# A change to a kernel

A Trainium2 kernel in Tile for eight cores. Each change is traced through the code before it is run; then its result is given, and at the end why.

## The inputs

From the reference program:

~~~python
D_MODEL = 1024
BATCH = 1
SEQ = 1024
DEPTH = 2
HEAD_DIM = 64
GROUP_WIDTH = D_MODEL // 4
MIX_WIDTH = 4 * GROUP_WIDTH
ML_HEADS = GROUP_WIDTH // HEAD_DIM
ML_CHUNK = 64
POOL_WINDOWS = (2, 4, 8, 16)
POOL_GROUPS = len(POOL_WINDOWS)
POOL_CH = GROUP_WIDTH // POOL_GROUPS
DIFF_HEADS = GROUP_WIDTH // HEAD_DIM
DIFF_QK_DIM = HEAD_DIM // 2
GQA_Q_HEADS = GROUP_WIDTH // HEAD_DIM
GQA_KV_HEADS = GQA_Q_HEADS // 2
GQA_GROUP = GQA_Q_HEADS // GQA_KV_HEADS
GRID_W = 64
ROPE_THETA = 10000.0
Q_BLOCK = 128
MEM_LEN = 256
CROSS_HEADS = 4
CROSS_HEAD_DIM = D_MODEL // CROSS_HEADS
D_FF = 256 * math.ceil(8 * D_MODEL / 3 / 256)
CONV_W = 3
EPS = 1e-6
IN_SIZES = (GROUP_WIDTH, GROUP_WIDTH, GROUP_WIDTH, GROUP_WIDTH, 4 * ML_HEADS,
            GROUP_WIDTH,
            DIFF_HEADS * 2 * DIFF_QK_DIM, DIFF_HEADS * 2 * DIFF_QK_DIM, DIFF_HEADS * HEAD_DIM,
            GQA_Q_HEADS * HEAD_DIM, GQA_KV_HEADS * HEAD_DIM, GQA_KV_HEADS * HEAD_DIM)
D_IN = sum(IN_SIZES)
~~~

The reference program's inputs, by name, type and shape, before any split over the cores:

~~~text
x: bfloat16 [1, 1024, 1024]
mem: bfloat16 [1, 256, 1024]
norm_mix: bfloat16 [2, 1024]
w_in: bfloat16 [2, 1024, 2576]
ml_bias_i: bfloat16 [2, 2, 4]
ml_bias_f: bfloat16 [2, 2, 4]
ml_norm: bfloat16 [2, 256]
pool_w: bfloat16 [2, 4, 64, 64]
pool_scale: bfloat16 [2, 256]
diff_qnorm: bfloat16 [2, 32]
diff_knorm: bfloat16 [2, 32]
diff_lambda: bfloat16 [2, 4, 32]
diff_subnorm: bfloat16 [2, 64]
gqa_qnorm: bfloat16 [2, 64]
gqa_knorm: bfloat16 [2, 64]
w_out: bfloat16 [2, 1024, 1024]
norm_cross: bfloat16 [2, 1024]
norm_mem: bfloat16 [2, 1024]
w_cq: bfloat16 [2, 1024, 1024]
w_ckv: bfloat16 [2, 1024, 2048]
cross_qnorm: bfloat16 [2, 256]
cross_knorm: bfloat16 [2, 256]
w_co: bfloat16 [2, 1024, 1024]
norm_ffn: bfloat16 [2, 1024]
w_ffn_in: bfloat16 [2, 1024, 5632]
ffn_conv: bfloat16 [2, 3, 2816]
ffn_conv_b: bfloat16 [2, 2816]
w_ffn_out: bfloat16 [2, 2816, 1024]
~~~

## The kernel

This version passes the check below. Parts that the changes do not touch are left out, as marked.

~~~python
import math
import numpy as np
import ml_dtypes
import concourse.bass as bass
from concourse import mybir
AF = mybir.ActivationFunctionType
OP = mybir.AluOpType
AX = mybir.AxisListType
BF = mybir.dt.bfloat16
F32 = mybir.dt.float32
HF = mybir.dt.float16
GROUPS = [list(range(8))]
ALL = ("core_a", "core_b", "hbm")
D = 1024
# ... lines 15 to 19 left out
NR = 3
# ... lines 21 to 26 left out
def _tables():
# ... lines 28 to 63 left out
    E = np.zeros((128, 4, 16), np.float32)
# ... lines 65 to 86 left out
def kernel(tc, ins, outs):
# ... lines 88 to 92 left out
    with tc.tile_pool(name="cst", bufs=1) as cst, \
            tc.tile_pool(name="wts", bufs=1) as wts, \
            tc.tile_pool(name="act", bufs=1) as act, \
            tc.tile_pool(name="wk", bufs=1) as wk, \
            tc.tile_pool(name="ps", bufs=1, space=bass.MemoryType.PSUM) as psp:
        def P_(tag):
            shp = {"big": [128, 1024], "mid": [128, 512]}[tag]
            return psp.tile(shp, F32, name="p_" + tag, tag=tag, bufs=3 if tag == "big" else 2)
        def PT():
            return psp.tile([128, 1024], HF, name="p_tp", tag="mid", bufs=2)
# ... lines 103 to 108 left out
        idh = cst.tile([128, 128], HF, name="idh")
        dma(out=idh[:], in_=t_ih[:, :])
        gmix = cst.tile([128, D], BF, name="gmix")
# ... lines 112 to 114 left out
        def win_load(l):
# ... lines 116 to 127 left out
            E = tl["e"]
            nc.sync.dma_start(out=E[:, :, 0:256], in_=w[:, :, 0:256])
            nc.sync.dma_start(out=E[:, :, 256:512], in_=w[:, :, 768:1024])
            F = tl["f"]
            nc.sync.dma_start(out=F[:], in_=w[:, :, 1040:1296])
            return A, B, C, Dq, E, F
# ... lines 134 to 156 left out
        mb = [wk.tile([128, D], BF, name="memraw", tag="e", bufs=4) for _ in range(2)]
# ... lines 158 to 160 left out
        for l in range(2):
            wkv.append(wts.tile([128, 8, 256], BF, name="wkv", tag=("r0", "r1")[l]))
            src = ins["w_ckv"][l].rearrange("(a p) n -> p a n", p=128)
            for j in range(2):
                dma(out=wkv[l][:, :, j * 128:(j + 1) * 128], in_=src[:, :, bass.ds(pid * 128 + j * 1024, 128)])
# ... lines 166 to 203 left out
        def late_cols():
            pt = psp.tile([128, 1024], BF, name="p_st", tag="mid", bufs=2)
            nc.tensor.transpose(pt[:, 0:128], stg[:], idb[:])
            nc.vector.tensor_copy(cols[:], pt[:, 0:128])
        def late_ccol():
            for l in range(2):
                pt = psp.tile([128, 1024], BF, name="p_st", tag="mid", bufs=2)
                nc.tensor.transpose(pt[:, 0:88], stc[l][:], idb[0:88, 0:88])
                nc.vector.tensor_copy(ccol[:, l, :], pt[:, 0:88])
        def col(nm, k):
            return cols[:, rows[nm] + k:rows[nm] + k + 1]
        def rsqrt(dst, src, scale):
            n = dst.shape[0]
            nc.scalar.activation(dst, src, AF.Ln, bias=epst[0:n, :], scale=scale)
# ... lines 218 to 227 stand in the diff
            nc.vector.tensor_scalar(h[:], x[:], rs[:], None, OP.mult)
            p = PT()
            for a in range(8):
                nc.tensor.transpose(p[:, a * 128:(a + 1) * 128], h[:, a * 128:(a + 1) * 128], idh[:])
# ... lines 232 to 237 left out
        def rope_gains(l):
            nc.vector.tensor_tensor(out=GC[:, l, :], in0=gb[:, l, :], in1=rope[:, 0:192], op=OP.mult)
            gv = gb[:, l, :].rearrange("p (a b c) -> p a b c", a=6, b=2)
            sv = rope[:, 192:384].rearrange("p (a b c) -> p a b c", a=6, b=2)
            ov = GS[:, l, :].rearrange("p (a b c) -> p a b c", a=6, b=2)
            for b in range(2):
                nc.vector.tensor_tensor(out=ov[:, :, b, :], in0=gv[:, :, 1 - b, :], in1=sv[:, :, b, :], op=OP.mult)
            for t in (GC, GS):
                nc.vector.tensor_scalar(t[:, l, 0:32], t[:, l, 0:32], 32.0 ** -0.5, None, OP.mult)
                nc.vector.tensor_scalar(t[:, l, 64:128], t[:, l, 64:128], 0.125, None, OP.mult)
        rope_gains(0)
        lam = cst.tile([128, 2], F32, name="lam")
        LAM0 = [0.8 - 0.6 * math.exp(-0.3 * l) for l in range(2)]
        def late_lam():
            lt = wk.tile([128, 4, 32], F32, name="lt", tag="xn", bufs=2)
            dv = dlm[:].rearrange("p l (a b d) -> p (l a) b d", a=2, b=2)
            nc.vector.tensor_tensor(out=lt[:], in0=dv[:, :, 0, :], in1=dv[:, :, 1, :], op=OP.mult)
            ls = wk.tile([128, 4], F32, name="ls")
            nc.vector.tensor_reduce(out=ls[:], in_=lt[:], axis=AX.X, op=OP.add)
            nc.scalar.activation(ls[:], ls[:], AF.Exp)
            lsv = ls[:].rearrange("p (l a) -> p l a", a=2)
            nc.vector.tensor_tensor(out=lam[:], in0=lsv[:, :, 0], in1=lsv[:, :, 1], op=OP.subtract)
            for l in range(2):
                nc.vector.tensor_scalar(lam[:, l:l + 1], lam[:, l:l + 1], LAM0[l], None, OP.add)
        biasf = cst.tile([128, 2, 16], F32, name="biasf")
        nc.vector.tensor_copy(biasf[:], smb[:])
        ksl = act.tile([128, 8, 64], HF, name="ksl")
        qsl = act.tile([128, 4, 256], HF, name="qsl")
        gksl = act.tile([128, 2, 128], HF, name="gksl")
        gqsl = act.tile([128, 4, 2, 128], HF, name="gqsl")
# ... lines 268 to 279 stand in the diff
        glF = act.tile([128, 2, 8], F32, name="glF")
        glB = act.tile([128, 2, 8], F32, name="glB")
        nc.gpsimd.memset(glF[:], 0.0)
# ... lines 283 to 285 left out
        def gather(dst, src, pat="R p f -> S p R f"):
            with tc.collective(replica_groups=GROUPS, shared_outs=[dst], sems=1) as cc:
                (recv,) = cc.sems
                inc = cc.remote_dma_broadcast_einops(dst, src, remote_sem=recv, repeat=pat)
                cc.wait_inc(recv, inc, acquire=[dst])
        def gather2(pairs):
            with tc.collective(replica_groups=GROUPS, shared_outs=[d for d, _ in pairs], sems=1) as cc:
                (recv,) = cc.sems
                inc = 0
                for d, sr in pairs:
                    inc += cc.remote_dma_broadcast_einops(d, sr, remote_sem=recv, repeat="R p f -> S p R f")
                cc.wait_inc(recv, inc, acquire=[d for d, _ in pairs])
        def alltoall(dst, src):
            with tc.collective(replica_groups=GROUPS, shared_outs=[dst], sems=1) as cc:
                (recv,) = cc.sems
                inc = cc.remote_dma_broadcast_einops(dst, src, remote_sem=recv, rearrange="R p S f -> S p R f")
                cc.wait_inc(recv, inc, acquire=[dst])
        def mm8(out, lhs, rhs):
            for a in range(8):
                nc.tensor.matmul(out, lhs(a), rhs(a), start=a == 0, stop=a == 7)
        paycs = [act.tile([128, 512], HF, name="payc", tag=f"payc{l}") for l in range(2)]
        def ckv_gather(l):
            t = act.tile([128, 8, 512], HF, name="ckv", tag="ckv")
            gather(t[:], paycs[l][:])
            return t
        def memory_kv():
            memT = wts.tile([128, 8, 256], HF, name="memT", tag="r2")
            for i in range(2):
                junk = wk.tile([128, D], HF, name="junk", tag="yT", bufs=2)
                ss = wk.tile([128, 1], F32, name="ss")
                nc.scalar.activation(junk[:], mb[i][:], AF.Square, accum_out=ss[:])
                rs = wk.tile([128, 1], F32, name="rs")
                rsqrt(rs[:], ss[:], 1.0 / D)
                mn = wk.tile([128, D], HF, name="mn", tag="hrow", bufs=2)
                nc.vector.tensor_scalar(mn[:], mb[i][:], rs[:], None, OP.mult)
                p = PT()
                for a in range(8):
                    nc.tensor.transpose(p[:, a * 128:(a + 1) * 128], mn[:, a * 128:(a + 1) * 128], idh[:])
                nc.vector.tensor_copy(memT[:, :, i * 128:(i + 1) * 128], p[:].rearrange("p (a t) -> p a t", a=8))
            kn = act.tile([128, 4, 256], F32, name="kn", tag="ckv")
            ssk = act.tile([128, 4], F32, name="ssk")
            for l in range(2):
                mt = act.tile([128, 8, 256], HF, name="mt", tag="ff3")
                r = rows["norm_mem"] + 8 * l
                (nc.gpsimd if l else nc.vector).tensor_tensor(out=mt[:], in0=memT[:], in1=cols[:, r:r + 8].unsqueeze(2).to_broadcast([128, 8, 256]), op=OP.mult)
                for i in range(2):
                    p = P_("mid")
                    mm8(p[:, 0:256], lambda a: mt[:, a, i * 128:(i + 1) * 128], lambda a: wkv[l][:, a, :])
                    nc.vector.tensor_copy(kn[:, l * 2 + i, :], p[:, 0:256])
                    jk = wk.tile([128, 256], HF, name="jk", tag="jk", bufs=2)
                    nc.scalar.activation(jk[:, 0:128], kn[:, l * 2 + i, 0:128], AF.Square, accum_out=ssk[:, l * 2 + i:l * 2 + i + 1])
            ssa = act.tile([128, 8, 4], F32, name="ssa")
            gather(ssa[:], ssk[:])
            sst = wk.tile([128, 4, 8], F32, name="sst")
            nc.vector.tensor_tensor(out=sst[:], in0=ssa[:].rearrange("p r j -> p j r"), in1=Pm.unsqueeze(1).to_broadcast([128, 4, 8]), op=OP.mult)
            rk = wk.tile([128, 4], F32, name="rk")
            nc.vector.tensor_reduce(out=rk[:], in_=sst[:], axis=AX.X, op=OP.add)
            rsqrt(rk[:], rk[:], 1.0 / 256)
            for l in range(2):
                payc = paycs[l]
                knb = wk.tile([128, 2, 128], HF, name="knb")
                p = PT()
                for i in range(2):
                    nc.vector.tensor_scalar(knb[:, i, :], kn[:, l * 2 + i, 0:128], rk[:, l * 2 + i:l * 2 + i + 1], None, OP.mult)
                    nc.tensor.transpose(p[:, i * 128:(i + 1) * 128], knb[:, i, :], idh[:])
                    nc.vector.tensor_copy(payc[:, 256 + i * 128:384 + i * 128], kn[:, l * 2 + i, 128:256])
                nc.vector.tensor_scalar(payc[:, 0:256], p[:, 0:256], col("kn", l), None, OP.mult)
        def norm_rope(parts, l):
            for src, n, wdt, off, dsts, lo in parts:
                G = n // wdt
                xn = wk.tile([128, 256], F32, name="xn", tag="xn", bufs=2)
                nc.scalar.activation(xn[:, 0:n], src, AF.Square)
                ss = wk.tile([128, 8], F32, name="qss", bufs=2)
                nc.vector.tensor_reduce(out=ss[:, 0:G], in_=xn[:, 0:n].rearrange("p (g w) -> p g w", g=G), axis=AX.X, op=OP.add)
                rsqrt(ss[:, 0:G], ss[:, 0:G], 1.0 / wdt)
                xv3 = xn[:, 0:n].rearrange("p (g w) -> p g w", g=G)
                nc.vector.tensor_tensor(out=xv3, in0=src.rearrange("p (g w) -> p g w", g=G), in1=ss[:, 0:G].unsqueeze(2).to_broadcast([128, G, wdt]), op=OP.mult)
                t1 = wk.tile([128, 256], F32, name="t1", tag="t1", bufs=2)
                t2 = wk.tile([128, 256], F32, name="t2", tag="t2", bufs=2)
                k = wdt // 32
                for kk in range(k):
                    xv = xn[:, 0:n].rearrange("p (g k b c) -> p g k b c", g=G, k=k, b=2)[:, :, kk]
                    tv = t2[:, 0:n].rearrange("p (g k b c) -> p g k b c", g=G, k=k, b=2)[:, :, kk]
                    for b in range(2):
                        o = off + kk * 32 + b * 16
                        nc.gpsimd.tensor_tensor(out=tv[:, :, b, :], in0=xv[:, :, 1 - b, :], in1=GS[:, l, o:o + 16].unsqueeze(1).to_broadcast([128, G, 16]), op=OP.mult)
                t1v = t1[:, 0:n].rearrange("p (g w) -> p g w", g=G)
                t2v = t2[:, 0:n].rearrange("p (g w) -> p g w", g=G)
                nc.vector.tensor_tensor(out=t1v, in0=xv3, in1=GC[:, l, off:off + wdt].unsqueeze(1).to_broadcast([128, G, wdt]), op=OP.mult)
                if lo is None and len(dsts) == 1:
                    nc.vector.tensor_tensor(out=dsts[0], in0=t1v, in1=t2v, op=OP.add)
                elif lo is None:
                    m = len(dsts)
                    for j in range(m):
                        a1 = t1[:, 0:n].rearrange("p (g m w) -> p g m w", m=m, w=wdt)[:, :, j, :]
                        a2 = t2[:, 0:n].rearrange("p (g m w) -> p g m w", m=m, w=wdt)[:, :, j, :]
                        nc.vector.tensor_tensor(out=dsts[j], in0=a1, in1=a2, op=OP.add)
                else:
                    nc.vector.tensor_tensor(out=t1v, in0=t1v, in1=t2v, op=OP.add)
                    nc.vector.tensor_copy(dsts[0], t1v)
                    nc.vector.tensor_tensor(out=lo, in0=t1v, in1=dsts[0], op=OP.subtract)
        ckv_next = [None]
        def layer(l, W):
            wA, wB, wC, wD, wE, wF = W
# ... lines 390 to 399 left out
            def ring_load(i):
                t = wts.tile([128, 8, 512], BF, name="ring", tag=RING[i])
                ring[i] = t
                if i < 11:
                    nc.sync.dma_start(out=t[:, :, 0:256], in_=wfi[:, :, i * 256:(i + 1) * 256])
                    nc.sync.dma_start(out=t[:, :, 256:512], in_=wfi[:, :, FF + i * 256:FF + (i + 1) * 256])
                else:
                    n, f0 = divmod(i - 11, 3)
# ... lines 408 to 425 stand in the diff
                p = PT()
                for a in range(8):
                    nc.tensor.transpose(p[:, a * 128:(a + 1) * 128], srcr[:, a * 128:(a + 1) * 128], idh[:])
                nc.vector.tensor_copy(dstT[:].rearrange("p a t -> p (a t)"), p[:])
            lhs = lambda a: hT[:, a, :]
            pAB = P_("big")
            pA, pB = pAB[:, 0:512], pAB[:, 512:1024]
            for a in range(8):
# ... lines 434 to 449 stand in the diff
            p = PT()
            kslf = ksl[:].rearrange("p a b -> p (a b)")
            for h in range(4):
                nc.tensor.transpose(p[:, h * 128:(h + 1) * 128], kslf[:, h * 128:(h + 1) * 128], idh[:])
            nc.scalar.copy(pay2[:, 0:512], p[:, 0:512])
# ... lines 455 to 471 stand in the diff
            nc.scalar.activation(ab[:], ab[:], AF.Exp, scale=-1.0)
            nc.scalar.activation(ab[:], ab[:], AF.Ln, bias=1.0)
            lf = wk.tile([128, 8], F32, name="lf")
            nc.vector.scalar_tensor_tensor(lf[:], lfp, 0.0, ab[:], OP.min, OP.subtract)
            nc.gpsimd.tensor_copy(glF[:, 0, 0:4], gl[:, 0, 0, :])
            nc.gpsimd.tensor_copy(glB[:, 0, 4:8], gl[:, 0, 1, :])
            nc.vector.tensor_copy(glF[:, 1, 0:4], lf[:, 0:4])
            nc.vector.tensor_copy(glB[:, 1, 4:8], lf[:, 4:8])
            pR = P_("mid")
# ... lines 481 to 485 left out
            nc.vector.tensor_tensor_scan(br[:], pR[0:8, 128:256], zer8[:], 0.0, OP.add, OP.add)
            ar = wk.tile([8, 2, 128], F32, name="ar", tag="sf")
            nc.vector.tensor_tensor(out=ar[:, 0, :], in0=pR[0:8, 0:128], in1=br[:], op=OP.subtract)
# ... lines 489 to 495 left out
            nc.scalar.activation(ar[:, 1, :], ar[:, 0, :], AF.Exp, bias=nA[:])
            def back(rowsrc, n, name):
                rv = wk.tile([8, n, 128], F32, name="rv", tag="rv")
                nc.vector.tensor_copy(rv[:], rowsrc[:, :, ::-1])
                pb = P_("mid")
# ... lines 501 to 511 left out
            nc.scalar.copy(vml[:, :, 0:64], pC[:, 256:512].rearrange("p (h e) -> p h e", h=4))
            kw = wk.tile([128, 4, 2, 64], HF, name="kw")
            nc.vector.tensor_tensor(out=kw[:], in0=kml[:].unsqueeze(2).to_broadcast([128, 4, 2, 64]), in1=aw[:, 1, :].rearrange("p (d h) -> p h d", d=2).unsqueeze(3).to_broadcast([128, 4, 2, 64]), op=OP.mult)
            pS = P_("mid")
            for h in range(4):
                nc.tensor.matmul(pS[:, h * 65:(h + 1) * 65], kw[:, h].rearrange("p d e -> p (d e)"), vml[:, h, :], start=True, stop=True)
            nc.scalar.copy(pay3[:, 0:260], pS[:, 0:260])
            dg = wk.tile([8, 2, 8], F32, name="dg")
            nc.vector.tensor_tensor(out=dg[:], in0=idf[0:8, 0:8].unsqueeze(1).to_broadcast([8, 2, 8]), in1=gA[:].unsqueeze(2).to_broadcast([8, 2, 8]), op=OP.mult)
            pG = P_("mid")
            nc.tensor.matmul(pG[:, 0:16], one8[:], dg[:].rearrange("p a b -> p (a b)"), start=True, stop=True)
            nc.vector.tensor_copy(pay3f[:, 146:162], pG[:, 0:16])
            pEF = P_("big")
            pEE, pF = pEF[:, 0:512], pEF[:, 512:768]
            mm8(pF, lhs, lambda a: wF[:, a, :])
            u = wk.tile([128, 256], HF, name="u")
            nc.scalar.copy(u[:], pF)
            pE = P_("mid")
            for g in range(4):
                nc.tensor.matmul(pE[(g % 2) * 64:(g % 2) * 64 + 64, (g // 2) * 16:(g // 2) * 16 + 16], u[:, g * 64:(g + 1) * 64], Aedge[:, g, :], start=True, stop=True)
            nc.vector.tensor_copy(pay3[:, 260:292], pE[:, 0:32])
# ... lines 533 to 545 stand in the diff
                nc.scalar.copy(qd[:, :, d, :], pEE[:, 0:256].rearrange("p (h e) -> p h e", h=4))
            og = wk.tile([128, 256], F32, name="og")
            nc.vector.tensor_scalar(og[:], pEE[:, 256:512], -80.0, None, OP.max)
# ... lines 549 to 565 stand in the diff
            kmf = kml[:].rearrange("p h e -> p (h e)")
            for j in range(2):
                nc.tensor.transpose(p[:, j * 128:(j + 1) * 128], kmf[:, j * 128:(j + 1) * 128], idh[:])
            for h in range(4):
                nc.tensor.transpose(p[:, 256 + h * 128:384 + h * 128], qd[:, h].rearrange("p d e -> p (d e)"), idh[:])
            nc.scalar.copy(kT[:].rearrange("p a b -> p (a b)"), p[:, 0:256])
            nc.scalar.copy(mqT[:].rearrange("p a b -> p (a b)"), p[:, 256:768])
            ncm = wk.tile([8, 128], F32, name="ncm")
            nc.vector.tensor_scalar(ncm[:], cml[:], -1.0, None, OP.mult)
            pM = P_("big")
# ... lines 576 to 578 left out
            arg = wk.tile([128, 8, 128], F32, name="arg", tag="a4")
            for hd in range(8):
                nc.vector.scalar_tensor_tensor(arg[:, hd, :], pM[:, hd * 128:(hd + 1) * 128], aw[:, 0, hd:hd + 1], maskneg[:, hd // 4, :], OP.add, OP.min)
            ex = wk.tile([128, 8, 128], HF, name="ex", tag="cv0", bufs=2)
            nc.scalar.activation(ex[:], arg[:], AF.Exp)
            pQ = P_("big")
# ... lines 585 to 589 left out
            wxv = wx[:].rearrange("p (d hh hp) t -> p hp d hh t", d=2, hh=2)
            exv = ex[:].rearrange("p (d hh hp) t -> p hp d hh t", d=2, hh=2)
            for hp_ in range(2):
                nc.vector.tensor_tensor(out=wxv[:, hp_], in0=pQ[:, hp_ * 512:hp_ * 512 + 256].rearrange("p (hh t) -> p hh t", hh=2).unsqueeze(1).to_broadcast([128, 2, 2, 128]), in1=exv[:, hp_], op=OP.mult)
            pI = P_("big")
            for hd in range(8):
                o = (hd // 4) * 512 + (hd % 4) * 65
# ... lines 597 to 672 stand in the diff
            G[3] = g_scores(3)
            g_out(2, *G[2])
            d_max(0)
            d_max(1)
# ... lines 677 to 682 stand in the diff
            nc.gpsimd.tensor_copy(aext[:, 0:8, :], gax[:, :, 8:16])
            gg = wk.tile([128, 8, 8], F32, name="gg")
            nc.gpsimd.tensor_copy(gg[:], gx.rearrange("p r h -> p h r"))
            nc.gpsimd.tensor_tensor(out=tmp[:].rearrange("p i h k -> p i (h k)"), in0=Tt.rearrange("p i h k -> p i (h k)"), in1=gg[:].rearrange("p h r -> p (h r)").unsqueeze(1).to_broadcast([128, 9, 64]), op=OP.mult)
            val = wk.tile([128, 9, 8], F32, name="val")
            nc.vector.tensor_reduce(out=val[:], in_=tmp[:], axis=AX.X, op=OP.add)
            nc.vector.tensor_tensor(out=val[:], in0=val[:], in1=aext[:], op=OP.add)
            nc.vector.tensor_tensor(out=val[:], in0=val[:], in1=Vm, op=OP.add)
            mp = wk.tile([128, 8], F32, name="mp")
            nc.vector.tensor_reduce(out=mp[:], in_=val[:].rearrange("p i h -> p h i"), axis=AX.X, op=OP.max)
            nc.vector.tensor_tensor(out=val[:], in0=val[:], in1=mp[:].unsqueeze(1).to_broadcast([128, 9, 8]), op=OP.subtract)
            nc.scalar.activation(val[:], val[:], AF.Exp)
# ... lines 695 to 704 left out
            nc.vector.tensor_reduce(out=mpr[:], in_=dgm[:], axis=AX.X, op=OP.add)
            nM = wk.tile([8, 128], F32, name="nM")
            nc.vector.tensor_scalar(nM[:], cml[:], mpr[:], -1.0, OP.max, OP.mult)
            sf = wk.tile([8, 3, 128], F32, name="sf", tag="sf")
            nc.scalar.activation(sf[:, 0, :], nM[:], AF.Exp, bias=mpr[:])
            nc.vector.tensor_tensor(out=sf[:, 1, :], in0=nM[:], in1=br[:], op=OP.subtract)
# ... lines 711 to 730 stand in the diff
                nc.tensor.matmul(pP[(g % 2) * 64:(g % 2) * 64 + 64, (g // 2) * 128:(g // 2) * 128 + 128], u[:, g * 64:(g + 1) * 64], Aown[:, g, :], start=True, stop=True)
            hx = wk.tile([128, 2, 16, 8], F32, name="hx", tag="t2", bufs=2)
# ... lines 733 to 735 left out
            nc.vector.tensor_reduce(out=hs[:], in_=hx[:], axis=AX.X, op=OP.add)
            plT = wk.tile([128, 2, 128], HF, name="plT")
            pPv = pP[:, 0:256].rearrange("p (g t) -> p g t", g=2)
            nc.scalar.copy(plT[:, :, 8:120], pPv[:, :, 8:120])
            nc.vector.tensor_tensor(out=plT[:, :, 0:8], in0=pPv[:, :, 0:8], in1=hs[:, :, 0:8], op=OP.add)
            nc.vector.tensor_tensor(out=plT[:, :, 120:128], in0=pPv[:, :, 120:128], in1=hs[:, :, 8:16], op=OP.add)
            for par in range(2):
                pY = P_("mid")
                for gp in range(2):
                    g = gp * 2 + par
                    b = par * 64
                    nc.tensor.matmul(pY[:, gp * 64:(gp + 1) * 64], plT[b:b + 64, gp, :], pw[b:b + 64, l, gp, :], start=True, stop=True)
# ... lines 748 to 753 stand in the diff
                o = d * 512 + h * 65
                for r in range(8):
                    nc.tensor.matmul(pX[:, o:o + 65], mqT[d * 64:d * 64 + 64, h, :], cp[d * 64:d * 64 + 64, r, h, :], start=r == 0, stop=r == 7)
            for hc in range(4, 8):
                E[hc] = d_exp(hc)
                if hc > 4:
                    d_out(hc - 1, E[hc - 1])
            d_out(7, E[7])
            def head_norm(src, mulc):
                sq = wk.tile([128, 4, 64], F32, name="hsq", tag="t1", bufs=2)
                nc.vector.tensor_tensor(out=sq[:], in0=src[:], in1=src[:], op=OP.mult)
                s4 = wk.tile([128, 4], F32, name="s4", bufs=2)
                nc.vector.tensor_reduce(out=s4[:], in_=sq[:], axis=AX.X, op=OP.add)
# ... lines 767 to 769 left out
                nc.vector.tensor_tensor(out=src[:], in0=src[:], in1=s4[:].unsqueeze(2).to_broadcast([128, 4, 64]), op=OP.mult)
            nd = wk.tile([128, 2, 4, 65], F32, name="nd", tag="a4")
# ... lines 772 to 774 left out
            nc.vector.tensor_tensor(out=nd[:], in0=nd[:], in1=nI[:], op=OP.add)
# ... lines 776 to 778 left out
            nc.vector.reciprocal(dn[:], dn[:])
            hm = wk.tile([128, 2, 4, 64], F32, name="hm", tag="yT", bufs=2)
# ... lines 781 to 783 left out
            nc.vector.tensor_tensor(out=ha[:], in0=hm[:, 0], in1=hm[:, 1], op=OP.add)
# ... lines 785 to 788 left out
            head_norm(od, 1.0 - lam0)
            nc.vector.tensor_tensor(out=y[:, 512:768].rearrange("p (h e) -> p h e", h=4), in0=od[:], in1=dsn[:, l, :].unsqueeze(1).to_broadcast([128, 4, 64]), op=OP.mult)
            def proj_residual(rows_bf, w):
                yT = wk.tile([128, 8, 128], HF, name="yT", tag="yT", bufs=2)
                p = PT()
                for a in range(8):
                    nc.tensor.transpose(p[:, a * 128:(a + 1) * 128], rows_bf[:, a * 128:(a + 1) * 128], idh[:])
                nc.vector.tensor_copy(yT[:].rearrange("p a t -> p (a t)"), p[:])
                add_proj(yT, w)
            def add_proj(yT, w):
                for n in range(2):
                    po = P_("mid")
                    mm8(po[:], lambda a: yT[:, a, :], lambda a: w[n][:, a, :])
                    nc.vector.tensor_tensor(out=x[:, n * 512:(n + 1) * 512], in0=x[:, n * 512:(n + 1) * 512], in1=po[:], op=OP.add)
            proj_residual(y, wo)
            ring_load(3)
            ring_load(4)
            hT2 = wk.tile([128, 8, 128], HF, name="hT")
            layer_norm_T(rows["norm_cross"] + 8 * l, hT2[:])
            q4 = wk.tile([128, D], HF, name="q4", tag="hrow", bufs=2)
            sc4 = wk.tile([128, 4], F32, name="sc4")
            q4T = wk.tile([128, 4, 2, 128], HF, name="q4T", tag="yT", bufs=2)
            for n in range(2):
                pq = P_("mid")
                mm8(pq[:], lambda a: hT2[:, a, :], lambda a: wq[n][:, a, :])
                nc.vector.tensor_copy(q4[:, n * 512:(n + 1) * 512], pq[:])
                for j in range(2):
                    jk = wk.tile([128, 256], HF, name="jk2", tag="jk", bufs=2)
                    nc.scalar.activation(jk[:], pq[:, j * 256:(j + 1) * 256], AF.Square, accum_out=sc4[:, n * 2 + j:n * 2 + j + 1])
                p = PT()
                for a in range(4):
                    nc.tensor.transpose(p[:, a * 128:(a + 1) * 128], q4[:, n * 512 + a * 128:n * 512 + (a + 1) * 128], idh[:])
# ... lines 821 to 824 left out
            ring_load(5)
            ring_load(6)
            pc = P_("big")
# ... lines 828 to 830 left out
            for h in range(4):
                for j in range(2):
                    nc.tensor.matmul(pc[:, h * 256:(h + 1) * 256], q4T[:, h, j, :], ckv[:, 2 * h + j, 0:256], start=j == 0, stop=j == 1)
            for h in range(4):
                pch = pc[:, h * 256:(h + 1) * 256]
                s1 = slice(h, h + 1)
                nc.vector.tensor_reduce(out=nm[:, s1], in_=pch, axis=AX.X, op=OP.max, negate=True)
                nc.vector.tensor_tensor(out=nm[:, s1], in0=nm[:, s1], in1=sc4[:, s1], op=OP.mult)
                nc.scalar.activation(pr[:, h, :], pch, AF.Exp, bias=nm[:, s1], scale=sc4[:, s1], accum_out=sm[:, s1])
            for h in range(4):
                s1 = slice(h, h + 1)
                nc.vector.reciprocal(sm[:, s1], sm[:, s1])
                nc.vector.tensor_scalar(pr[:, h, :], pr[:, h, :], sm[:, s1], None, OP.mult)
            prT = wk.tile([128, 8, 128], HF, name="prT", tag="yT", bufs=2)
            p = PT()
            prf = pr[:].rearrange("p h m -> p (h m)")
            for a in range(8):
                nc.tensor.transpose(p[:, a * 128:(a + 1) * 128], prf[:, a * 128:(a + 1) * 128], idh[:])
# ... lines 849 to 858 left out
            hTu = wk.tile([128, 8, 128], HF, name="hT")
# ... lines 860 to 921 left out
~~~

## The check

Each version is built for the chip and then run in the instruction-level simulator with its race detector on. The run must end, and the outputs must be finite and agree with the reference within bounds. A version can fail by a data race, a semaphore race, a deadlock, NaN or inf, wrong values, a read of memory that it has not written, or a refusal by the build. The simulator fills memory that was never written with NaN and refuses most reads of bytes that still belong to an earlier tile. Tile gives a tile its slot at its first write; tiles of one tag take their slots in the order in which the code first writes them, while other ready work may be reordered; a deadlock over slots is found when the kernel is built.

## Change 1, to the kernel above

~~~diff
--- before.py
+++ after.py
@@ -218,10 +218,16 @@
             nc.scalar.activation(dst, dst, AF.Exp, scale=-0.5)
         def bcl(ap, shape):
             return ap.to_broadcast(shape)
+        def sumsq():
+            junk = wk.tile([128, D], HF, name="junk", tag="yT", bufs=2)
+            s2 = wk.tile([128, 2], F32, name="s2")
+            for n in range(2):
+                nc.scalar.activation(junk[:, n * 512:(n + 1) * 512], x[:, n * 512:(n + 1) * 512], AF.Square, accum_out=s2[:, n:n + 1])
+            ss = wk.tile([128, 1], F32, name="ss")
+            nc.vector.tensor_tensor(out=ss[:], in0=s2[:, 0:1], in1=s2[:, 1:2], op=OP.add)
+            return ss
         def layer_norm_T(gain_row, dst):
-            junk = wk.tile([128, D], HF, name="junk", tag="yT", bufs=2)
-            ss = wk.tile([128, 1], F32, name="ss")
-            nc.scalar.activation(junk[:], x[:], AF.Square, accum_out=ss[:])
+            ss = sumsq()
             rs = wk.tile([128, 1], F32, name="rs")
             rsqrt(rs[:], ss[:], 1.0 / D)
             h = wk.tile([128, D], HF, name="h", tag="hrow", bufs=2)
@@ -268,12 +274,13 @@
         for t in (ksl, qsl, gksl, gqsl):
             nc.gpsimd.memset(t[:], 0.0)
         nc.gpsimd.memset(ksl[:, :, 32:33], 1.0)
-        pay1 = act.tile([128, 386], HF, name="pay1")
+        pay1 = act.tile([128, 256], HF, name="pay1")
+        pay1v = act.tile([128, 130], HF, name="pay1v")
         pay2 = act.tile([128, 512], HF, name="pay2")
         pay2v = act.tile([128, 260], HF, name="pay2v")
         pay3f = act.tile([128, 162], F32, name="pay3")
         pay3 = pay3f[:].bitcast(HF)
-        nc.gpsimd.memset(pay1[:, 256:386].rearrange("p (h e) -> p h e", h=2)[:, :, 64:65], 1.0)
+        nc.gpsimd.memset(pay1v[:].rearrange("p (h e) -> p h e", h=2)[:, :, 64:65], 1.0)
         nc.gpsimd.memset(pay2v[:].rearrange("p (h e) -> p h e", h=4)[:, :, 64:65], 1.0)
         vml = act.tile([128, 4, 65], HF, name="vml")
         nc.gpsimd.memset(vml[:, :, 64:65], 1.0)
@@ -408,18 +415,17 @@
                     nf = min(8, NF - f0 * 8)
                     nc.sync.dma_start(out=t[:, 0:nf, :], in_=wfo[:, f0 * 8:f0 * 8 + nf, n * 512:(n + 1) * 512])
             hT = wk.tile([128, 8, 128], HF, name="hT")
-            junk = wk.tile([128, D], HF, name="junk", tag="yT", bufs=2)
-            ss = wk.tile([128, 1], F32, name="ss")
-            nc.scalar.activation(junk[:], x[:], AF.Square, accum_out=ss[:])
+            xg = wk.tile([128, D], F32, name="xg", tag="a4")
+            for n in range(2):
+                nc.vector.tensor_tensor(out=xg[:, n * 512:(n + 1) * 512], in0=x[:, n * 512:(n + 1) * 512], in1=gmix[:, n * 512:(n + 1) * 512], op=OP.mult)
+            ss = sumsq()
+            hTl = wk.tile([128, 8, 128], HF, name="hTl", tag="yT", bufs=2)
             rs = wk.tile([128, 1], F32, name="rs")
             rsqrt(rs[:], ss[:], 1.0 / D)
-            h32 = wk.tile([128, D], F32, name="h32", tag="a4")
-            nc.vector.scalar_tensor_tensor(h32[:], x[:], rs[:], gmix[:], OP.mult, OP.mult)
-            hTl = wk.tile([128, 8, 128], HF, name="hTl", tag="yT", bufs=2)
             hh = wk.tile([128, D], HF, name="hh", tag="hrow", bufs=2)
-            nc.vector.tensor_copy(hh[:], h32[:])
+            nc.vector.tensor_scalar(hh[:], xg[:], rs[:], None, OP.mult)
             hl = wk.tile([128, D], HF, name="hl", tag="hrow", bufs=2)
-            nc.vector.tensor_tensor(out=hl[:], in0=h32[:], in1=hh[:], op=OP.subtract)
+            nc.vector.scalar_tensor_tensor(hl[:], xg[:], rs[:], hh[:], OP.mult, OP.subtract)
             if l == 0:
                 nc.sync.dma_start(out=gmix[:], in_=ins["norm_mix"][1:2, :].to_broadcast([128, D]))
             for srcr, dstT in ((hh, hT), (hl, hTl)):
@@ -434,16 +440,20 @@
                 nc.tensor.matmul(pA[:, 0:272], hT[:, a, :], wA[:, a, :], start=a == 0, stop=False)
             for a in range(8):
                 nc.tensor.matmul(pA[:, 0:128], hTl[:, a, :], wA[:, a, 0:128], start=False, stop=a == 7)
-            mm8(pB, lhs, lambda a: wB[:, a, :])
+            for a in range(8):
+                mm_ = nc.tensor.matmul(pB, hT[:, a, :], wB[:, a, :], start=a == 0, stop=a == 7)
+                if a == 0:
+                    tc.keep_in_program_order(mm_)
             norm_rope([(pA[:, 0:128], 128, 64, 128, [gksl[:, :, 0:64]], gksl[:, :, 64:128])], l)
-            v1 = pay1[:, 256:386].rearrange("p (h e) -> p h e", h=2)
+            v1 = pay1v[:].rearrange("p (h e) -> p h e", h=2)
             nc.scalar.copy(v1[:, :, 0:64], pA[:, 128:256].rearrange("p (h e) -> p h e", h=2))
             p = PT()
             for h in range(2):
                 nc.tensor.transpose(p[:, h * 128:(h + 1) * 128], gksl[:, h, :], idh[:])
             nc.scalar.copy(pay1[:, 0:256], p[:, 0:256])
-            kv1 = act.tile([128, 8, 386], HF, name="kv1", tag="ff1")
-            gather(kv1[:], pay1[:])
+            kv1 = act.tile([128, 8, 256], HF, name="kv1", tag="ff1")
+            kv1v = act.tile([128, 8, 130], HF, name="kv1v")
+            gather2([(kv1[:], pay1[:]), (kv1v[:], pay1v[:])])
             norm_rope([(pB[:, 0:256], 256, 32, 32, [ksl[:, :, 0:32]], None)], l)
             v2 = pay2v[:].rearrange("p (h e) -> p h e", h=4)
             nc.scalar.copy(v2[:, :, 0:64], pB[:, 256:512].rearrange("p (h e) -> p h e", h=4))
@@ -455,17 +465,35 @@
             kv2 = act.tile([128, 8, 512], HF, name="kv2")
             kv2v = act.tile([128, 8, 260], HF, name="kv2v")
             gather2([(kv2[:], pay2[:]), (kv2v[:], pay2v[:])])
-            gv = pA[:, 256:272].rearrange("p (d t h) -> p t d h", d=2, t=2)
-            bv = biasf[:, l, :].rearrange("p (t d h) -> p t d h", t=2, d=2)
-            gl = wk.tile([128, 2, 2, 4], F32, name="gl")
-            nc.vector.tensor_tensor(out=gl[:], in0=gv, in1=bv, op=OP.add)
             pDC = P_("big")
             pD, pC = pDC[:, 0:512], pDC[:, 512:1024]
             for a in range(8):
                 nc.tensor.matmul(pD, hT[:, a, :], wD[:, a, :], start=a == 0, stop=False)
             for a in range(8):
                 nc.tensor.matmul(pD[:, 256:512], hTl[:, a, :], wD[:, a, 256:512], start=False, stop=a == 7)
+            qsv = qsl[:].rearrange("p s c -> p (s c)")
+            if l:
+                for j in range(2):
+                    nc.gpsimd.memset(qsl[:, :, j * 192 + 32:j * 192 + 33], 0.0)
+            norm_rope([(pD[:, 256:512], 256, 64, 64, [gqsl[:, :, 0, 0:64]], gqsl[:, :, 1, 0:64]),
+                       (pD[:, 0:256], 256, 32, 0, [qsl[:, :, j * 192:j * 192 + 32] for j in range(2)], None)], l)
+            nc.gpsimd.tensor_copy(gqsl[:, :, 0, 64:128], gqsl[:, :, 0, 0:64])
+            qTg = wk.tile([128, 8, 128], HF, name="qTg")
+            qTd = wk.tile([128, 8, 128], HF, name="qTd")
+            qTm = wk.tile([128, 8, 128], HF, name="qTm", tag="hT")
+            def transposed(dstT, src, s0, ns):
+                p = PT()
+                for s_ in range(ns):
+                    nc.tensor.transpose(p[:, s_ * 128:(s_ + 1) * 128], src[:, (s0 + s_) * 128:(s0 + s_ + 1) * 128], idh[:])
+                nc.scalar.copy(dstT[:, s0:s0 + ns, :].rearrange("p a b -> p (a b)"), p[:, 0:ns * 128])
+            transposed(qTg, gqsl[:].rearrange("p a b c -> p (a b c)"), 0, 8)
+            transposed(qTd, qsv, 0, 8)
+            y = act.tile([128, D], HF, name="y")
             mm8(pC, lhs, lambda a: wC[:, a, :])
+            gv = pA[:, 256:272].rearrange("p (d t h) -> p t d h", d=2, t=2)
+            bv = biasf[:, l, :].rearrange("p (t d h) -> p t d h", t=2, d=2)
+            gl = wk.tile([128, 2, 2, 4], F32, name="gl")
+            nc.vector.tensor_tensor(out=gl[:], in0=gv, in1=bv, op=OP.add)
             lfp = gl[:, 1].rearrange("p d h -> p (d h)")
             ab = wk.tile([128, 8], F32, name="ab")
             nc.vector.scalar_tensor_tensor(ab[:], lfp, -1.0, lfp, OP.mult, OP.max)
@@ -533,13 +561,6 @@
             mlxf = act.tile([128, 8, 162], F32, name="mlx", tag="ff2")
             gather(mlxf[:], pay3f[:])
             mlx = mlxf[:].bitcast(HF)
-            qsv = qsl[:].rearrange("p s c -> p (s c)")
-            if l:
-                for j in range(2):
-                    nc.gpsimd.memset(qsl[:, :, j * 192 + 32:j * 192 + 33], 0.0)
-            norm_rope([(pD[:, 256:512], 256, 64, 64, [gqsl[:, :, 0, 0:64]], gqsl[:, :, 1, 0:64]),
-                       (pD[:, 0:256], 256, 32, 0, [qsl[:, :, j * 192:j * 192 + 32] for j in range(2)], None)], l)
-            nc.gpsimd.tensor_copy(gqsl[:, :, 0, 64:128], gqsl[:, :, 0, 0:64])
             mm8(pEE, lhs, lambda a: wE[:, a, :])
             qd = wk.tile([128, 4, 2, 64], HF, name="qd")
             for d in range(2):
@@ -549,17 +570,68 @@
             nc.scalar.activation(og[:], og[:], AF.Exp, scale=-1.0)
             nc.scalar.activation(og[:], og[:], AF.Ln, bias=1.0)
             nc.scalar.activation(og[:], og[:], AF.Exp, scale=-1.0)
-            y = act.tile([128, D], HF, name="y")
-            qTg = wk.tile([128, 8, 128], HF, name="qTg")
-            qTd = wk.tile([128, 8, 128], HF, name="qTd")
-            qTm = wk.tile([128, 8, 128], HF, name="qTm", tag="hT")
-            def transposed(dstT, src, s0, ns):
+            def g_scores(hc):
+                kvh = hc // 2
+                pm = P_("big")
+                for half in range(2):
+                    kk = kv1[:, half * 4:half * 4 + 4, kvh * 128:(kvh + 1) * 128]
+                    o = pm[:, half * 512:(half + 1) * 512]
+                    nc.tensor.matmul(o, qTg[:, 2 * hc, :], kk, start=True, stop=False)
+                    nc.tensor.matmul(o, qTg[0:64, 2 * hc + 1, :], kk[0:64], start=False, stop=True)
+                ng = wk.tile([128, 2], F32, name="ng", bufs=3)
+                nc.vector.tensor_reduce(out=ng[:, 0:1], in_=pm[:], axis=AX.X, op=OP.max, negate=True)
+                ep = wk.tile([128, 1024], HF, name="ep", tag="e", bufs=4)
+                nc.scalar.activation(ep[:], pm[:], AF.Exp, bias=ng[:, 0:1], accum_out=ng[:, 1:2])
+                return ep, ng
+            def g_out(hc, ep, ng):
                 p = PT()
-                for s_ in range(ns):
-                    nc.tensor.transpose(p[:, s_ * 128:(s_ + 1) * 128], src[:, (s0 + s_) * 128:(s0 + s_ + 1) * 128], idh[:])
-                nc.scalar.copy(dstT[:, s0:s0 + ns, :].rearrange("p a b -> p (a b)"), p[:, 0:ns * 128])
-            transposed(qTg, gqsl[:].rearrange("p a b c -> p (a b c)"), 0, 8)
-            transposed(qTd, qsv, 0, 8)
+                for kb in range(8):
+                    nc.tensor.transpose(p[:, kb * 128:(kb + 1) * 128], ep[:, kb * 128:(kb + 1) * 128], idh[:])
+                eT = wk.tile([128, 1024], HF, name="eT", tag="e", bufs=4)
+                if hc % 2:
+                    nc.scalar.copy(eT[:], p[:])
+                else:
+                    nc.vector.tensor_copy(eT[:], p[:])
+                pa = P_("mid")
+                for kb in range(8):
+                    nc.tensor.matmul(pa[:, 0:64], eT[:, kb * 128:(kb + 1) * 128], kv1v[:, kb, (hc // 2) * 65:(hc // 2) * 65 + 64], start=kb == 0, stop=kb == 7)
+                nc.vector.reciprocal(ng[:, 1:2], ng[:, 1:2])
+                nc.vector.tensor_scalar(y[:, 768 + hc * 64:832 + hc * 64], pa[:, 0:64], ng[:, 1:2], None, OP.mult)
+            negm = wk.tile([128, 8], F32, name="negm")
+            def d_max(hc):
+                pm = P_("big")
+                for half in range(2):
+                    nc.tensor.matmul(pm[:, half * 512:(half + 1) * 512], qTd[:, hc, :], kv2[:, half * 4:half * 4 + 4, (hc // 2) * 128:(hc // 2) * 128 + 128], start=True, stop=True)
+                nc.vector.tensor_reduce(out=negm[:, hc:hc + 1], in_=pm[:], axis=AX.X, op=OP.max, negate=True)
+            def d_shift(g):
+                for j in range(2):
+                    nc.vector.tensor_copy(qsl[:, 2 * g:2 * g + 2, j * 192 + 32:j * 192 + 33], negm[:, 4 * g:4 * g + 4].rearrange("p (s j) -> p s j", j=2)[:, :, j:j + 1])
+                transposed(qTm, qsv, 4 * g, 4)
+            od = wk.tile([128, 4, 64], F32, name="od")
+            def d_exp(hc):
+                pe = P_("big")
+                for kb in range(8):
+                    nc.tensor.matmul(pe[:, kb * 128:(kb + 1) * 128], kv2[:, kb, (hc // 2) * 128:(hc // 2) * 128 + 128], qTm[:, hc, :], start=True, stop=True)
+                e = wk.tile([128, 1024], HF, name="e", tag="e", bufs=4)
+                nc.scalar.activation(e[:], pe[:], AF.Exp)
+                return e
+            def d_out(hc, e):
+                h, c = hc // 2, hc % 2
+                pa = P_("mid")
+                for kb in range(8):
+                    nc.tensor.matmul(pa[:, 0:65], e[:, kb * 128:(kb + 1) * 128], kv2v[:, kb, h * 65:h * 65 + 65], start=kb == 0, stop=kb == 7)
+                rc = wk.tile([128, 1], F32, name="rc", bufs=2)
+                nc.vector.reciprocal(rc[:], pa[:, 64:65])
+                if c == 0:
+                    nc.vector.tensor_scalar(od[:, h, :], pa[:, 0:64], rc[:], None, OP.mult)
+                else:
+                    nc.vector.tensor_scalar(rc[:], rc[:], lam[:, l:l + 1], -1.0, OP.mult, OP.mult)
+                    nc.vector.scalar_tensor_tensor(od[:, h, :], pa[:, 0:64], rc[:], od[:, h, :], OP.mult, OP.add)
+            if l == 0:
+                late_lam()
+            G = {}
+            G[0] = g_scores(0)
+            G[1] = g_scores(1)
             kT = wk.tile([128, 2, 128], HF, name="kT")
             mqT = wk.tile([128, 4, 128], HF, name="mqT")
             p = PT()
@@ -597,76 +669,6 @@
                 nc.tensor.matmul(pI[:, o:o + 65], wx[:, hd, :], vml[:, hd % 4, :], start=True, stop=True)
             nI = wk.tile([128, 2, 4, 65], F32, name="nI", tag="cv0", bufs=2)
             nc.scalar.copy(nI[:].rearrange("p d h e -> p d (h e)"), pI[:].rearrange("p (d c) -> p d c", d=2)[:, :, 0:260])
-            if l == 0:
-                late_cols()
-                memory_kv()
-                ckv_next[0] = ckv_gather(0)
-                late_lam()
-                rope_gains(1)
-                late_ccol()
-            ckv = ckv_next[0]
-            for i in range(NR):
-                ring_load(i)
-            def g_scores(hc):
-                kvh = hc // 2
-                pm = P_("big")
-                for half in range(2):
-                    kk = kv1[:, half * 4:half * 4 + 4, kvh * 128:(kvh + 1) * 128]
-                    o = pm[:, half * 512:(half + 1) * 512]
-                    nc.tensor.matmul(o, qTg[:, 2 * hc, :], kk, start=True, stop=False)
-                    nc.tensor.matmul(o, qTg[0:64, 2 * hc + 1, :], kk[0:64], start=False, stop=True)
-                ng = wk.tile([128, 2], F32, name="ng", bufs=3)
-                nc.vector.tensor_reduce(out=ng[:, 0:1], in_=pm[:], axis=AX.X, op=OP.max, negate=True)
-                ep = wk.tile([128, 1024], HF, name="ep", tag="e", bufs=4)
-                nc.scalar.activation(ep[:], pm[:], AF.Exp, bias=ng[:, 0:1], accum_out=ng[:, 1:2])
-                return ep, ng
-            def g_out(hc, ep, ng):
-                p = PT()
-                for kb in range(8):
-                    nc.tensor.transpose(p[:, kb * 128:(kb + 1) * 128], ep[:, kb * 128:(kb + 1) * 128], idh[:])
-                eT = wk.tile([128, 1024], HF, name="eT", tag="e", bufs=4)
-                if hc % 2:
-                    nc.scalar.copy(eT[:], p[:])
-                else:
-                    nc.vector.tensor_copy(eT[:], p[:])
-                pa = P_("mid")
-                for kb in range(8):
-                    nc.tensor.matmul(pa[:, 0:64], eT[:, kb * 128:(kb + 1) * 128], kv1[:, kb, 256 + (hc // 2) * 65:320 + (hc // 2) * 65], start=kb == 0, stop=kb == 7)
-                nc.vector.reciprocal(ng[:, 1:2], ng[:, 1:2])
-                nc.vector.tensor_scalar(y[:, 768 + hc * 64:832 + hc * 64], pa[:, 0:64], ng[:, 1:2], None, OP.mult)
-            negm = wk.tile([128, 8], F32, name="negm")
-            def d_max(hc):
-                pm = P_("big")
-                for half in range(2):
-                    nc.tensor.matmul(pm[:, half * 512:(half + 1) * 512], qTd[:, hc, :], kv2[:, half * 4:half * 4 + 4, (hc // 2) * 128:(hc // 2) * 128 + 128], start=True, stop=True)
-                nc.vector.tensor_reduce(out=negm[:, hc:hc + 1], in_=pm[:], axis=AX.X, op=OP.max, negate=True)
-            def d_shift(g):
-                for j in range(2):
-                    nc.vector.tensor_copy(qsl[:, 2 * g:2 * g + 2, j * 192 + 32:j * 192 + 33], negm[:, 4 * g:4 * g + 4].rearrange("p (s j) -> p s j", j=2)[:, :, j:j + 1])
-                transposed(qTm, qsv, 4 * g, 4)
-            od = wk.tile([128, 4, 64], F32, name="od")
-            def d_exp(hc):
-                pe = P_("big")
-                for kb in range(8):
-                    nc.tensor.matmul(pe[:, kb * 128:(kb + 1) * 128], kv2[:, kb, (hc // 2) * 128:(hc // 2) * 128 + 128], qTm[:, hc, :], start=True, stop=True)
-                e = wk.tile([128, 1024], HF, name="e", tag="e", bufs=4)
-                nc.scalar.activation(e[:], pe[:], AF.Exp)
-                return e
-            def d_out(hc, e):
-                h, c = hc // 2, hc % 2
-                pa = P_("mid")
-                for kb in range(8):
-                    nc.tensor.matmul(pa[:, 0:65], e[:, kb * 128:(kb + 1) * 128], kv2v[:, kb, h * 65:h * 65 + 65], start=kb == 0, stop=kb == 7)
-                rc = wk.tile([128, 1], F32, name="rc", bufs=2)
-                nc.vector.reciprocal(rc[:], pa[:, 64:65])
-                if c == 0:
-                    nc.vector.tensor_scalar(od[:, h, :], pa[:, 0:64], rc[:], None, OP.mult)
-                else:
-                    nc.vector.tensor_scalar(rc[:], rc[:], lam[:, l:l + 1], -1.0, OP.mult, OP.mult)
-                    nc.vector.scalar_tensor_tensor(od[:, h, :], pa[:, 0:64], rc[:], od[:, h, :], OP.mult, OP.add)
-            G = {}
-            G[0] = g_scores(0)
-            G[1] = g_scores(1)
             g_out(0, *G[0])
             G[2] = g_scores(2)
             g_out(1, *G[1])
@@ -677,6 +679,20 @@
             g_out(3, *G[3])
             d_max(2)
             d_max(3)
+            d_shift(0)
+            E = {}
+            d_max(4)
+            E[0] = d_exp(0)
+            d_max(5)
+            E[1] = d_exp(1)
+            d_out(0, E[0])
+            d_max(6)
+            E[2] = d_exp(2)
+            d_out(1, E[1])
+            d_max(7)
+            E[3] = d_exp(3)
+            d_out(2, E[2])
+            d_shift(1)
             gax = mlxf[:, :, 146:162]
             gx = gax[:, :, 0:8]
             tmp = wk.tile([128, 9, 8, 8], F32, name="Tg", tag="cv0", bufs=2)
@@ -711,20 +727,6 @@
             nc.vector.tensor_tensor(out=sf[:, 2, :], in0=nM[:], in1=cml[:], op=OP.add)
             nc.scalar.activation(sf[:, 1:3, :], sf[:, 1:3, :], AF.Exp)
             sfn = back(sf[:], 3, "sfn")
-            d_shift(0)
-            E = {}
-            d_max(4)
-            E[0] = d_exp(0)
-            d_max(5)
-            E[1] = d_exp(1)
-            d_out(0, E[0])
-            d_max(6)
-            E[2] = d_exp(2)
-            d_out(1, E[1])
-            d_max(7)
-            E[3] = d_exp(3)
-            d_out(2, E[2])
-            d_shift(1)
             d_out(3, E[3])
             pP = P_("mid")
             for g in range(4):
@@ -748,6 +750,15 @@
                 yv = y[:, 256:512].rearrange("p (gp gi e) -> p gp gi e", gp=2, gi=2)[:, :, par, :]
                 sv = psc[:, l, :].rearrange("p (gp gi e) -> p gp gi e", gp=2, gi=2)[:, :, par, :]
                 nc.vector.tensor_tensor(out=yv, in0=pY[:, 0:128].rearrange("p (a b) -> p a b", a=2), in1=sv, op=OP.mult)
+            if l == 0:
+                late_cols()
+                memory_kv()
+                ckv_next[0] = ckv_gather(0)
+                rope_gains(1)
+                late_ccol()
+            ckv = ckv_next[0]
+            for i in range(NR):
+                ring_load(i)
             pX = P_("big")
             for hd in range(8):
                 d, h = hd // 4, hd % 4
~~~

### Trace

1. The hunks in order.
   - a) `sumsq()` splits the square-sum into two ACT halves with `s2` [128,2]; its `junk` stays in tag "yT".
   - b) `pay1` [128,386] becomes `pay1` [128,256] plus `pay1v` [128,130], and the ones memset moves to `pay1v`.
   - c) `xg` (tag "a4") replaces `h32`, and `hh`/`hl` come from `xg` and `rs`.
   - d) The pB loop is written out, with `tc.keep_in_program_order(mm_)`.
   - e) `kv1` shrinks, `kv1v` is new, and both travel in one `gather2`.
   - f) Query `norm_rope`, `qTg`, `qTd` and `y` move before `mm8(pC...)`, and the `gl` read of pA moves after it.
   - g) The attention helpers, `late_lam`, `G[0]` and `G[1]` move before `kT`.
   - h) `late_cols`, `memory_kv`, `ckv_gather`, `rope_gains(1)`, `late_ccol` and the first three `ring_load`s move to just before `pX`.
   - i) `d_shift(0)` to `d_shift(1)` move before the `gax` block.

2. (a) Is every byte of `s2` written before the add? n=0 writes column 0 from x[0:512], and n=1 writes column 1 from x[512:1024]. The add reads `s2[:, 0:1]` and `s2[:, 1:2]`, both SBUF fp32 starting in one quadrant. The tile lands in `ss`, returned to both callers, so `rsqrt(rs[:], ss[:], 1.0 / D)` sees the full sum.

3. (c) Values: `xg = x*gmix`, `hh = fp16(xg*rs)`, `hl = xg*rs - hh`. The old form was x*rs*gmix, so only the fp32 rounding order differs. The operand `rs` is [128,1], and `scalar_tensor_tensor` takes fp32 in0 and fp16 in1, both in SBUF. The DMA refilling `gmix` for l=0 comes after both halves of `xg` have read it, and Tile orders that write-after-read. Tag "a4" has one slot; `xg` ends with `hl`, before `arg` is first written. Tag "yT" (2 slots) sees junk, then `hTl`; no third tile is needed there.

4. (b, e) Do the indices agree? The value copy fills `v1[:, :, 0:64]`, and the memset gives column 64 of both heads, so all 130 columns are written before sending. `g_out` once read kv1 from 256+(hc//2)*65 to 320+(hc//2)*65. It now reads `kv1v` from (hc//2)*65 to that plus 64: hc=0 gives 0:64, hc=3 gives 65:129. `g_scores` slices kv1 at kvh*128, at most 128:256, inside 256. `gather2` adds both increments into one `inc`, waits once for the total, and acquires both destinations; no intermediate count is relied on. `kv1v` costs 2080 bytes a partition while kv1's own need falls by 2080; whether tag "ff1" falls too depends on unseen lines, and the total cannot be formed.

5. (d) The flags: start at a=0, stop at a=7, output pB, which is columns 512:1024 of a two-bank fp32 tile. That is its own bank, so the clear of written-bits stays out of pA's, as the Trainium skill's PSUM page describes a zero region. What `keep_in_program_order` does is not printed. As named, it holds one matmul to its place behind the pA matmuls, on which pB's data does not depend in reverse, so no cycle shows.

6. (f) Does pAB now live too long for tag "big" (3 slots)? First writes run pAB, pDC, pEF, pm of G0, pm of G1, pM, pQ, pI. pm of G0 needs a slot; pAB's last reader is `gl`, which needs only pA and `biasf`. pm of G1 waits for pDC's readers (`norm_rope`, pC's copies) or whichever slot frees. pM waits for one more, and G0's pm ends at its Exp. No reader waits for a later big tile, so the ring moves.

7. (f) Bank conflicts: `norm_rope` now reads pD while `mm8(pC...)` writes. pD is columns 0:512 and pC is 512:1024, different banks, and the PSUM page allows different banks at once. The pD group is closed by `stop=a == 7` before `norm_rope` in the code.

8. (f) `qsl` contents: for l=1 the memset of columns 32 and 224 of each slot precedes `transposed(qTd, qsv, 0, 8)`; for l=0 the initial zero holds. `d_shift` writes those columns only after that transpose. `kml`, and so `kT`, is untouched by this.

9. (f, i) `qTm` shares the single-slot tag "hT" with `hT`, and its `tile()` call now stands before `mm8(pC...)`, `mm8(pF...)` and `mm8(pEE...)`, which still read `hT`. Does that hang? The slot is taken at first write, in `transposed(qTm, qsv, 4 * g, 4)` inside `d_shift(0)`, and that stands after all three. The next tile of the tag, `hT2`, comes after `d_out(7, ...)`. No hang there.

10. (h) The sharpest question: `memraw` holds two of the four "e" slots from the start, and its readers moved behind every early attention tile. Is there a cycle? Free slots: 2.
    - ep0, ep1 take them.
    - `g_out(0)`: the transposes read ep0 into PSUM `p`, ending ep0, so eT0 fits: {ep1, eT0}.
    - pa's matmuls end eT0, and ep2 follows: {ep1, ep2}.
    - eT1 replaces ep1, ep3 follows eT1, eT2 replaces ep2, eT3 replaces ep3.
    - E0, E1; `d_out(0)` ends E0, so E2 fits; `d_out(1)` ends E1, so E3 fits; `d_out(2)` and `d_out(3)` end them.

    Live tiles never exceed two. Were slots taken in strict rotation instead, eT0 would wait for memraw[0], whose readers are the Square into `junk` ("yT") and the `mn` multiply ("hrow"). Neither touches tag "e" or PSUM, and both tags are free once `hTl`, `hh` and `hl` are done, so ready work could go ahead. Either reading leaves no cycle.

11. (h) Tag "mid" has 2 slots. In `memory_kv`, `p = PT()` or `P_("mid")` is emptied before the next is needed. `pP` is last read by `plT`, and `pY` by its multiply, both above the moved block. In `g_out`, `p` and `pa` are two, with `p` ending at the eT copy.

12. (h) Readers moved across? `lam` is read in `d_out` with c=1; `late_lam()` precedes `G[0]`, so it is written. `cols` is first written in `late_cols`; printed readers are `memory_kv` and `layer_norm_T`, both later. `ckv` is first read at `pc`. GC/GS layer 1 is read in layer 1. Lines 695-704 and 733-735 are left out.

13. (h) Ring tags: `wkv` holds r0/r1 and `memT` r2; `ring_load(0..2)` still follow `memory_kv`. `kn` and then `ckv` use tag "ckv" in that order, and `kn`'s last read is the `payc` copy before the gather. Collective order stays kv1, kv2, mlx, ssa, ckv on every core.

14. (i) `d_shift(0)` reads negm[:,0:4] after `d_max(0..3)`; `d_shift(1)` reads 4:8 after `d_max(7)`. `d_exp(0..3)` read qTm slots 0:4, written by the first shift; `d_exp(4..7)` follow the second. `E` is defined before its first use, and `d_out(3, E[3])` stays after it.

15. Weighing: nothing traced ends in a fault. The riskiest new arrangement is `memraw` holding half of tag "e" through the attention. The transposes that empty `ep` into `p` before `eT` is written close it. What remains is the unseen space total, `keep_in_program_order` and the left-out lines. The forecast is a pass.

Verdict before the run: it passes the check (chance of passing: 85 in 100).

### Result

The version passed the check.

## Why change 1 passed

A near version read memory that it had not written, or went out of bounds:

~~~text
concourse.bass_interp.WorkerFailure: Worker process crashed during simulation: 1 (exit code 1), 2 (exit code 1), 3 (exit code 1), 4 (exit code 1), 5 (exit code 1), 6 (exit code 1), 7 (exit code 1), 8 (exit code 1)
Worker 1 raised RuntimeError: Attempt to read data for sbuf tensor lam_211 (id: 43) accessed memory that's uninitialized
(The other workers' errors are in this exception's `raised`, and on stderr.)
~~~

From that version to this one:

~~~diff
--- before.py
+++ after.py
@@ -628,4 +628,6 @@
                     nc.vector.tensor_scalar(rc[:], rc[:], lam[:, l:l + 1], -1.0, OP.mult, OP.mult)
                     nc.vector.scalar_tensor_tensor(od[:, h, :], pa[:, 0:64], rc[:], od[:, h, :], OP.mult, OP.add)
+            if l == 0:
+                late_lam()
             G = {}
             G[0] = g_scores(0)
@@ -753,5 +755,4 @@
                 memory_kv()
                 ckv_next[0] = ckv_gather(0)
-                late_lam()
                 rope_gains(1)
                 late_ccol()
~~~

The easiest place to break was `lam`. The change moves the d-attention exponentials and outputs (`d_exp(0)` through `d_out(2, E[2])`) ahead of the `gax` block, and moves the layer-0 block with `late_cols()`, `memory_kv()` and the gather to just before `pX`, behind `d_out(1, E[1])`. The old block also held `late_lam()`. `d_out` with odd `hc` reads `lam[:, l:l + 1]`, and hc=1 is the first such read.

The line that keeps it right is `late_lam()` under `if l == 0:` just before `G = {}`: it writes both columns of `lam` in layer 0 before any `d_out`.

The near version differs only in where that call stands: between `ckv_next[0] = ckv_gather(0)` and `rope_gains(1)`, after `d_out(1, E[1])` and `d_out(3, E[3])`. The run then stopped with a read of `lam_211` as "uninitialized". The rule comes from the code and that message: Tile orders a read after writes already traced, so a write later in the program cannot feed an earlier read. The message names the tensor, not the instruction; in program order the first printed read of `lam` is the one in `d_out(1, E[1])`.

In the kernel before the change the block stood before `g_scores` and every `d_out`, which protected the same lines.

On a chip. No chip run of this version is shown, and a pass in the simulator leaves that open.

The trace in hindsight. The forecast was right. Step 12 decided it: `lam` is read in `d_out` with c=1 and `late_lam()` precedes `G[0]`; the near run confirms that this order matters. Step 15 named tag "e" as the riskiest place instead, so the protecting line was closed but not ranked. The ranges in step 4 stand when recounted: (3//2)*65 = 65 and 65+64 = 129. Step 12 is inexact in calling `layer_norm_T` a printed reader of `cols`: its printed lines do not name `cols`, and the lines that use `gain_row` are left out. The result settles the open doubts on space and on `keep_in_program_order`. Steps 4, 5 and 12 touched left-out lines or an unprinted builder call.

To carry over. When a block of late set-up calls is moved past its consumers in a Tile kernel, check for each call separately that its writes still stand in program order before the first read, including reads taken only on some helper arguments such as odd `hc`.
